# A change to a kernel

A Trainium2 kernel in raw Bass. Each change is traced through the code before it is run; then its result is given, and at the end why.

## The inputs

From the reference program:

~~~python
D_MODEL = 2048
BATCH = 1
SEQ = 256
DEPTH = 2
GRID_W = 64
A_HEAD_DIM = 128
A_WIDTH = D_MODEL // 2
A_HEADS = A_WIDTH // A_HEAD_DIM
HGRN_CHUNK = 64
B_WIDTH = D_MODEL // 2
B_GROUP_DIM = 128
B_GROUPS = B_WIDTH // B_GROUP_DIM
B_CHUNK = 128
IN0_COLS = 5 * A_WIDTH + 2 * B_WIDTH
MIX0_WIDTH = A_WIDTH + B_WIDTH
C_HEAD_DIM = 128
C_Q_HEADS = D_MODEL // C_HEAD_DIM
C_KV_HEADS = C_Q_HEADS // 4
C_GROUP = C_Q_HEADS // C_KV_HEADS
C_Q_BLOCK = 128
ROPE_THETA = 10000.0
IN1_COLS = (C_Q_HEADS + 2 * C_KV_HEADS) * C_HEAD_DIM
MIX1_WIDTH = C_Q_HEADS * C_HEAD_DIM
D_FF = 5632
CONV_W = 3
N_EVEN = (DEPTH + 1) // 2
N_ODD = DEPTH // 2
ALPHA = (2.0 * DEPTH) ** 0.25
BETA = (8.0 * DEPTH) ** -0.25
LN_EPS = 1e-5
RMS_EPS = 1e-6
DEPTH_2 = 1
D_RNN = 2048
RNN_BLOCKS = 16
RNN_BLOCK_W = D_RNN // RNN_BLOCKS
CONV_W_2 = 4
LRU_C = 8.0
HEAD_DIM = 128
HEADS_PER_GROUP = 8
DILATED_GROUPS = ((128, 1), (512, 4), (2048, 16))
N_GROUPS = len(DILATED_GROUPS)
ATTN_BLOCK = 128
def setup_inputs(seed=0):
    out = dict(first_inputs(seed))
    for name, value in second_inputs(seed + 1).items():
        if name != "x":
            out[name + "_2"] = value
    return out
def setup_inputs(seed=0):
    import zlib
    import numpy as np
    out = dict(_drawn_inputs(seed))
    spreads = {}
    factors = {'hgrn_lb_table': 4.589,
     'hgrn_norm_g': 8.0,
     'gmlp_ln_g': 8.0,
     'gmlp_ln_b': 8.0,
     'gmlp_bias': 8.0,
     'q_norm_g': 8.0,
     'k_norm_g': 8.0,
     'ffn_conv_b': 3.836,
     'b_rg_2': 8.0,
     'b_ig_2': 8.0,
     'ln_post_g_2': 3.938}
    for name, (base, spread) in spreads.items():
        noise = np.random.default_rng([zlib.crc32(name.encode()), seed]).standard_normal(out[name].shape)
        drawn = base * np.exp(spread * noise) if base else spread * noise
        out[name] = __import__('jax').numpy.asarray(drawn.astype(out[name].dtype))
    for name, factor in factors.items():
        out[name] = (out[name] * factor).astype(out[name].dtype)
    return out
~~~

## The kernel

This version passes the check below. Parts that the changes do not touch are left out, as marked.

~~~python
import math
from contextlib import ExitStack
import numpy as np
import concourse.bass as bass
from concourse import mybir
from concourse.alu_op_type import AluOpType as ALU
F32 = mybir.dt.float32
F32R = mybir.dt.float32r
I32 = mybir.dt.int32
ACT = mybir.ActivationFunctionType
AX = mybir.AxisListType.X
P = 128
T = 256
# ... lines 14 to 18 left out
HT = 1024 // P
CK, CF = 4, 4
CHUNK = CK * CF * P
NRAW, NHI = 4, 3
# ... lines 23 to 34 left out
TASK0, CHUNK0, NTASK, NCHUNK_OF = {}, {}, {}, {}
# ... lines 36 to 40 left out
NCHUNKS = _c
# ... lines 42 to 52 left out
FEEDS = {"mix0_out": ("up0", 0), "down0": ("attn_in", 1), "attn_out": ("up1", 2), "down1": ("rnn_in", 3)}
FED_BY = {nxt: (name, occ) for name, (nxt, occ) in FEEDS.items()}
PARS = [("hgrn_lb_table", 3 * HT), ("hgrn_norm_g", HT),
# ... lines 56 to 59 left out
PAR0, _c = {}, 0
for _name, _n in PARS:
    PAR0[_name] = _c
    _c += _n
NPAR = _c
ROWS = ["ln1_g0", "ln1_b0", "ln2_g0", "ln2_b0", "ln1_g1", "ln1_b1", "ln2_g1", "ln2_b1", "ln_pre", "ln_post"]
CONS = [("ident", P), ("seg_start", T), ("fw_mask", 4 * P), ("bw_mask", 4 * P),
# ... lines 67 to 69 left out
CON0, _c = {}, 0
for _name, _n in CONS:
    CON0[_name] = _c
    _c += _n
NCON = _c
def program(nc, d):
    ctx = ExitStack()
    with ctx:
        base = (nc.sbuf_base + 63) // 64 * 64
        at = [base]
        def place(name, shape, dt=F32, offset=None):
            size = 4 * int(np.prod(shape[1:]))
# ... lines 82 to 84 left out
            return nc.alloc_sbuf_tensor_at(name, shape, dt, offset=offset)
        raw0 = at[0]
        raw = place("w_raw", [P, NRAW, CHUNK])
        wlo = place("w_lo", [P, NRAW, CHUNK], F32R, raw0)
        whi = place("w_hi", [P, NHI, CHUNK], F32R)
# ... lines 90 to 98 left out
        par = place("par", [P, NPAR])
        ident = place("ident", [P, P])
        ones = place("ones", [P, P])
        eps = place("eps", [P, 8])
        lbs = place("lower_bound", [P, 4 * HT])
# ... lines 104 to 109 left out
        def over(start, pieces):
            out, o = [], start
            for shape in pieces:
                names[0] += 1
                out.append(place(f"over{names[0]}", shape, F32, o))
                o += (4 * int(np.prod(shape[1:])) + 31) // 32 * 32
            return out, o
        acc = ctx.enter_context(nc.psum_tensor("acc", [P, 8, 2 * T], F32))
        (gpad, vpad, gconv, vconv), end = over(W0, [[P, 4, T + 2], [P, 4, T + 2], [P, 4, T], [P, 4, T]])
        assert end <= W0 + WSIZE
        (_, etmp), end = over(W0, [[P, 5 * T], [P, 4, T]])
# ... lines 121 to 130 left out
        (pre_squares,), _ = over(U0, [[P, 2, DM]])
        (last_squares,), _ = over(U0 + 4 * 32 * T, [[P, 2, DM]])
        (y_tok,), _ = over(U0 + 4 * 48 * T, [[P, 2, DM]])
        (post_row,), _ = over(U0 + 4 * 80 * T, [[P, DM]])
        def sem(name):
            return ctx.enter_context(nc.semaphore(name))
# ... lines 137 to 142 stand in the diff
        x_landed = [sem("x_landed%d" % q) for q in range(4)]
        par_landed = sem("par_landed")
        con_landed = sem("con_landed")
        consts_ready = sem("consts_ready")
        lb_exp = sem("lb_exp")
        lb_max = sem("lb_max")
        x_hi = sem("x_hi")
        z_landed = sem("z_landed")
        rows_landed = sem("rows_landed")
        pre_landed = sem("pre_landed")
        post_landed = sem("post_landed")
        block_done = sem("block_done")
        ln_var = sem("ln_var")
        ln_std = sem("ln_std")
        ln_shift = sem("ln_shift")
        tok_norm = sem("tok_norm")
        x_tok = sem("x_tok")
        turned = sem("turned")
        z_norm = sem("z_norm")
        squares = sem("squares")
        out_ready = sem("out_ready")
        out_stored = sem("out_stored")
        block = ctx.enter_context(nc.Block())
        on = [name for name, _, _ in STAGES]
        def col(name, i=0, n=1):
            return par[:, bass.ds(PAR0[name] + i, n)]
# ... lines 169 to 174 left out
        def cast_chunk(act, n):
            act.wait_ge(raw_landed[n % NRAW], 16 * (n // NRAW + 1))
            if n >= NHI:
                act.wait_ge(chunk_used, n - NHI + 1)
            act.activation(whi[:, n % NHI, :], raw[:, n % NRAW, :], ACT.Copy).then_inc(weights_hi, 1)
        def split_chunk(dve, n):
# ... lines 181 to 186 stand in the diff
            for i in range(NTASK[name] // 2):
                for t in range(per):
                    for c in range(1, nch):
# ... lines 190 to 199 stand in the diff
                                piece(eng, n + 3)
                            if not (last or evicts) and after_task:
                                after_task(i, t, TASK0[name] + i * per + t, n)
        def multiply(pe, name, moving, ready=None, extra=None, banks_read=None, before_k=None, by_token=()):
            per, nch = 2, NCHUNK_OF[name]
            for i in range(NTASK[name] // 2):
                for t in range(per):
                    pe.wait_ge(acc_free, TASK0[name] + i * per + t + 1)
                    if banks_read:
                        banks_read(i, t)
                    for c in range(nch):
                        n = CHUNK0[name] + i * (per * nch) + t * nch + c
                        if extra:
# ... lines 213 to 223 stand in the diff
                        first = before_k and isinstance(i, int) and (i, t) == (0, 0)
                        if first and c == nch - 1:
                            for kk in range(CK):
                                before_k(CK * c + kk)
                        for f, kk in places:
# ... lines 229 to 234 stand in the diff
                            if k == 0:
                                nc.tensor.matmul(*both, start=True, stop=False)
                                last = nc.tensor.matmul(*rest, start=False, stop=False)
                            else:
                                nc.tensor.matmul(*rest, start=False, stop=False)
                                last = nc.tensor.matmul(*both, start=False,
                                                        stop=(k == CK * nch - 1))
                        last.then_inc(chunk_used, 1)
        def token_chunk(c, n, bank0, nch):
            for kk in range(CK):
                k = CK * c + kk
                at0 = kk * CF * P
                hi, lo = whi[:, n % NHI, at0:at0 + CF * P], wlo[:, n % NRAW, at0:at0 + CF * P]
                for b in range(2):
                    dst = acc[:, bank0 + b, :]
                    x_hi_b, x_lo_b = (xhl[:, k, x0 + b * P:x0 + (b + 1) * P] for x0 in (0, T))
                    nc.tensor.matmul(dst, x_hi_b, hi, start=(k == 0), stop=False)
                    nc.tensor.matmul(dst, x_hi_b, lo, start=False, stop=False)
                    last = nc.tensor.matmul(dst, x_lo_b, hi, start=False, stop=(k == CK * nch - 1))
            return last
        def multiply_by_token(pe, name, moving, ready=None, banks_read=None):
            per, nch = 2, NCHUNK_OF[name]
            for i in range(NTASK[name] // 2):
                for t in range(per):
# ... lines 259 to 265 stand in the diff
                        pe.wait_ge(weights_split, n + 1)
                        if c < nch - 1:
                            places = [(b, kk) for kk in range(CK) for b in range(2)]
# ... lines 269 to 285 stand in the diff
            return hid[:, k, a:b]
        def ready_from(name):
            def ready(pe, c):
                pe.wait_ge(moving_ready, READY0[name] + c + 1)
            return ready
        def halves(bank):
            return acc[:, bank, :].rearrange("p (h n) -> p n h", h=2)
        def read_out(dst, bank):
            return nc.vector.tensor_reduce(dst, halves(bank), AX, ALU.add)
        def dve_store(first_tile):
            def after(i, t, task, n):
                nc.vector.wait_ge(chunk_used, n + 1)
                for f in range(CF):
# ... lines 299 to 301 left out
        def keep_clock(pe, n):
            for _ in range(n):
# ... lines 304 to 306 left out
        def lo_part(dve, q, src, count, dst=None):
            dst = xhl[:, 4 * q:4 * q + 4, :] if dst is None else dst
            dve.wait_ge(x_hi, count)
            nc.vector.tensor_tensor(dst[:, :, T:2 * T], src, dst[:, :, 0:T].bitcast(F32), ALU.subtract)\
                .then_inc(moving_ready, 1)
        def hi_part(act, q, src, dst=None):
            dst = xhl[:, 4 * q:4 * q + 4, :] if dst is None else dst
            nc.scalar.activation(dst[:, :, 0:T], src, ACT.Copy).then_inc(x_hi, 1)
        def wait_block(eng, name, q, b, n):
            if b == 0:
                eng.wait_ge(block_done, BLOCK0[name] + q + 1)
            else:
                eng.wait_ge(chunk_used, n + 1)
        def part(b, at0, n):
            return z[:, b, at0:at0 + n]
        def affine(dve, b, at0, n):
            zp = part(b, at0, n)
            dve.scalar_tensor_tensor(zp, zp, moments[:, b, 0:1], row_g[:, at0:at0 + n], ALU.subtract, ALU.mult)
            dve.drain()
            return dve.scalar_tensor_tensor(zp, zp, rst[:, b:b + 1], row_b[:, at0:at0 + n], ALU.mult, ALU.add)
        def group_cols(g):
            return GROUPS[g][0] * P, GROUPS[g][1] * P
        def group_affine(dve, nxt, g, b):
            at0, n = group_cols(g)
            if nxt == "rnn_in":
                o = dve.scalar_tensor_tensor(u_tok[:, b, at0:at0 + n], part(b, at0, n), rst[:, b:b + 1],
                                             pre_row[:, at0:at0 + n], ALU.mult, ALU.mult)
            elif g < 2:
                o = affine(dve, b, at0, n)
            else:
                zp = part(b, at0, n)
                dve.wait_ge(tok_norm, 6 * FED_BY[nxt][1] + 2 * (g - 2) + b + 1)
                dve.tensor_tensor(zp, zp, row_g[:, at0:at0 + n], ALU.mult)
                dve.drain()
                o = dve.tensor_tensor(zp, zp, row_b[:, at0:at0 + n], ALU.add)
            if b:
                o.then_inc(x_tok, 1)
        def group_norm(act, occ, g, b):
            zp = part(b, *group_cols(g))
            act.wait_ge(ln_shift, 2 * occ + b + 1)
# ... lines 347 to 354 left out
        def dve_store_half(hf):
            by_feature = dve_store(dil_tile(0, 0) if hf == 0 else None)
            def after(i, t, task, n):
# ... lines 358 to 361 left out
                dve.wait_ge(chunk_used, n + 1)
                first = dil_tile(hf, 2 * i + t)
                if (i, t) in V_BY_TOKEN:
                    for b in range(2):
                        o = dve.tensor_copy(flat(tiles(first + 2 * b, 2)), acc[:, 4 * t + b, :])
                else:
                    for f in range(CF):
# ... lines 369 to 371 left out
        def dve_residual(name):
            occ = FEEDS[name][1]
            def after(i, t, task, n):
# ... lines 375 to 377 left out
                for b in range(2):
# ... lines 379 to 381 left out
                    if b:
                        o.then_inc(acc_free, 1)
                    dve.drain()
                    dve.bn_stats(stats[:, b, q, :], zp)
# ... lines 386 to 394 stand in the diff
                        else:
                            dve_shift(dve, b)
                            group_affine(dve, FEEDS[name][0], 0, b)
            return after
# ... lines 399 to 403 left out
        def pair_lo(dve, nxt, j):
            dve.wait_ge(x_hi, READY0[nxt] + j + 1)
            dst = xhl[:, 2 * j:2 * j + 2, :]
            dve.tensor_tensor(dst[:, :, T:2 * T], pair_ps(j), dst[:, :, 0:T].bitcast(F32), ALU.subtract)               .then_inc(moving_ready, 1)
        def pair_hi(act, nxt, j):
            act.wait_ge(turned, NPAIR * FED_BY[nxt][1] + j + 1)
            act.activation(xhl[:, 2 * j:2 * j + 2, 0:T], pair_ps(j), ACT.Copy).then_inc(x_hi, 1)
        def group_turn(pe, nxt, g):
            src = u_tok if nxt == "rnn_in" else z
            k0, n = GROUPS[g]
            pe.wait_ge(x_tok, NGROUP * FED_BY[nxt][1] + g + 1)
            for k in range(k0, k0 + n):
                for b in range(2):
                    o = pe.transpose(acc[:, 4 + k // 2 % 4, (k % 2) * T + b * P:(k % 2) * T + (b + 1) * P],
                                     src[:, b, k * P:(k + 1) * P], ident[:])
                if k % 2:
                    o.then_inc(turned, 1)
        def turn_before(pe, nxt):
            def before_k(k):
                if k in TURN_BEFORE:
                    group_turn(pe, nxt, TURN_BEFORE[k])
                if k % 2 == 0:
                    pe.wait_ge(moving_ready, READY0[nxt] + k // 2 + 1)
            return before_k
        def norm_pe(pe, nxt):
            keep_clock(pe, 16)
            group_turn(pe, nxt, 0)
        def norm_dve(dve, name):
            nxt = FEEDS[name][0]
            if name == "down1":
# ... lines 434 to 437 left out
                group_affine(dve, nxt, 0, 0)
                group_affine(dve, nxt, 0, 1)
            group_affine(dve, nxt, 1, 0)
            pair_lo(dve, nxt, 0)
            group_affine(dve, nxt, 1, 1)
# ... lines 443 to 448 stand in the diff
                group_affine(dve, nxt, 3, b)
            split_chunk(dve, CHUNK0[nxt] + 2)
        def norm_act(act, name):
            nxt, occ = FEEDS[name]
            def root(b):
# ... lines 454 to 459 stand in the diff
                    for q in range(4):
                        act.wait_ge(z_norm, 4 * b + q + 1)
                        act.activation(pre_squares[:, b, 512 * q:512 * q + 512], part(b, 512 * q, 512), ACT.Square,
                                       accum_out=parts[:, b, q:q + 1]).then_inc(squares, 1)
# ... lines 464 to 466 left out
            if norms:
                group_norm(act, occ, 2, 0)
            pair_hi(act, nxt, 0)
            if norms:
                for g, b in ((2, 1), (3, 0), (3, 1)):
                    group_norm(act, occ, g, b)
            pair_hi(act, nxt, 1)
            if norms:
                for b in range(2):
                    group_norm(act, occ, 4, b)
            for j in (2, 3):
                pair_hi(act, nxt, j)
            cast_chunk(act, CHUNK0[nxt] + 2)
        def first_act(name, between):
            def run(i, t, c):
                if isinstance(i, int) and (i, t) == (0, 0) and c < 3:
                    for j in (2 * c + 2, 2 * c + 3):
                        pair_hi(nc.scalar, name, j)
                    if name == "rnn_in" and c == 1:
                        nc.scalar.dma_start(w_gates[:], d["w_gates"]).then_inc(ru["con"], 16)
                    if name == "attn_in" and c == 1:
                        for dst, cn, n in ((cos1, "rope1_cos", T), (sin1, "rope1_sin", T)):
                            nc.scalar.dma_start(dst[:], d["con"][:, CON0[cn]:CON0[cn] + n]).then_inc(at_["con"], 16)
# ... lines 490 to 510 left out
        def load_row(act, dst, row, landed):
            act.dma_start(dst, d["rows"][row:row + 1, :].partition_broadcast(P)).then_inc(landed, 16)
        def tail_act(name):
            occ = FEEDS[name][1]
            def run(i, t, c):
                act = nc.scalar
                if (i, t, c) == (0, 1, 1):
                    if name.startswith("down"):
                        act.wait_ge(hid_ready, (int(name[4]) + 1) * FG + 1)
                    load_row(act, row_g[:], 2 * occ, rows_landed)
                    load_row(act, row_b[:], 2 * occ + 1, rows_landed)
                if name == "down1" and (i, t, c) == (1, 1, 9):
                    act.wait_ge(chunk_used, CHUNK0[name] + 3 * NCHUNK_OF[name] + 8)
# ... lines 524 to 527 left out
        gate_conv = sem("gate_conv")
        val_conv = sem("val_conv")
        gate_silu = sem("gate_silu")
        hid_ready = sem("hid_ready")
        def conv(layer, pad, out, i, val, tiles):
            dve = nc.vector
            w0 = PAR0["ffn_conv_w"] + layer * 3 * 2 * FT + val * FT
            b0 = PAR0["ffn_conv_b"] + layer * 2 * FT + val * FT
            def c(first, f):
                return par[:, bass.ds(first + i * 4 + f, 1)]
# ... lines 538 to 546 left out
        def dve_pad(i, t, task, n):
            nc.vector.wait_ge(chunk_used, n + 1)
            for f in range(CF):
# ... lines 550 to 578 left out
        def pool_hidden(layer):
            pool = nc.gpsimd
            for i in loop(pool, FG):
# ... lines 582 to 587 left out
                pool.tensor_tensor(hid[:, bass.ds(i * 4, 4), T:2 * T], vconv[:],
                                   hid[:, bass.ds(i * 4, 4), 0:T].bitcast(F32), ALU.subtract)\
# ... lines 590 to 594 left out
        F0, V0, I0, UU0, Q0, G0, K0, L0 = 0, 2 * HT, 3 * HT, 4 * HT, 5 * HT, 6 * HT, 7 * HT, 9 * HT
        VT0, IT0, QT0, GT0 = V0 // 4, I0 // 4, Q0 // 4, G0 // 4
        (qmid, prob, state, decay, bwm), end = over(
            X0, [[P, 2, 4, T], [P, 2, 8, P], [P, 2, 4 * 3, P], [P, 2 * HT, NSEG], [P, 4, P]])
        assert end <= X0 + 4 * MT * 2 * T
        osq = u[:, V0:V0 + HT, :]
        (_, seg1, fwm), end = over(W0, [[P, 2 * T + 3 * T + 8 * T], [P, T], [P, 4, P]])
        assert end <= W0 + WSIZE
        (_, gm_bias, gm_ws), _ = over(W0, [[P, 5 * T], [P, HT * P], [P, HT, P]])
        (gm_row_g, gm_row_b), end = over(U0 + 4 * Q0 * T, [[P, HT * P], [P, HT * P]])
# ... lines 605 to 610 left out
        hg = {n: sem("hg_" + n) for n in (
            "sig", "gate", "key", "log", "diff", "exp", "klast", "kmid", "ktok_ps", "ktok",
            "silu", "masks", "zeroed", "qdiff", "qexp", "qmid", "cumexp", "qcum", "kv_ps", "state", "score_ps", "prob",
            "out_ps", "out", "sq", "ms_ps", "rn", "done")}
        gm = {n: sem("gm_" + n) for n in ("rows", "var", "std", "norm", "con", "out_ps", "done")}
        def pcol(name, off=0):
            return par[:, PAR0[name] + off:PAR0[name] + off + 1]
        def flat(x):
            return x.rearrange("p a n -> p (a n)")
        def utile(first, n, i):
            return u[:, bass.ds(i * n + first, n), :]
        def tiles(first, n=4):
            return u[:, first:first + n, :]
        def segs(t3):
            return t3.rearrange("p a (s c) -> p (a s) c", c=SEG)
        def seg_point(t3, point):
            n = t3.shape[1] * NSEG
            return segs(t3)[:, :, point:point + 1].to_broadcast([P, n, SEG])
        POINTS = ((SEG // 2 - 1, SEG - 1), (SEG // 2, 0))
# ... lines 630 to 636 stand in the diff
                act.wait_ge(acc_free, j + 3)
                act.activation(tiles(F0 + 4 * j), tiles(F0 + 4 * j), ACT.Sigmoid).then_inc(hg["sig"], 1)
            if c == 1 and task == 2:
                for dst, row in ((gm_row_g, "gmlp_ln_g"), (gm_row_b, "gmlp_ln_b")):
                    act.dma_start(dst[:], d[row].partition_broadcast(P)).then_inc(gm["rows"], 16)
# ... lines 642 to 644 left out
            if c == 2 and 0 <= task - 3 < 4:
                k = task - 3
                act.wait_ge(hg["ktok_ps"], k + 1)
                for b in range(2):
                    o = act.activation(flat(tiles(L0 + 4 * k + 2 * b, 2)), acc[:, b0 + b, :], ACT.Copy)
# ... lines 650 to 653 left out
            if c == 3 and 0 <= task - 2 < 4:
                k = task - 2
                act.wait_ge(hg["diff"], k + 1)
                act.activation(tiles(L0 + 4 * k), tiles(L0 + 4 * k), ACT.Exp)
# ... lines 658 to 660 left out
            if c == 1 and task == 8:
                act.wait_ge(hg["kmid"], 4)
                act.dma_start(gm_ws[:], d["gmlp_ws"]).then_inc(gm["con"], 16)
                act.dma_start(gm_bias[:], d["gmlp_bias"].partition_broadcast(P)).then_inc(gm["con"], 16)
            if c == 1 and GT0 <= j < GT0 + 2:
                act.wait_ge(acc_free, j + 3)
                act.activation(tiles(4 * j), tiles(4 * j), ACT.Silu).then_inc(hg["silu"], 1)
# ... lines 668 to 673 stand in the diff
                dve.tensor_tensor(row(0), row(1), row(2), ALU.add)
                dve.drain()
                dve.tensor_tensor(row(0), row(0), row(3), ALU.add)
                dve.drain()
                dve.reciprocal(row(0), row(0))
                dve.drain()
                dve.tensor_tensor(row(0), row(0), row(1), ALU.mult)
                dve.drain()
                dve.tensor_scalar(row(1), row(0), -1.0, 1.0, ALU.mult, ALU.add)
# ... lines 683 to 688 stand in the diff
                dve.drain()
                f = tiles(F0 + 4 * k)
                dve.tensor_tensor(segs(tiles(L0 + 4 * k)), seg_point(f, POINTS[k // 2][1]), segs(f), ALU.subtract)
            if c == 2 and 0 <= j < 4:
                dve.wait_ge(hg["sig"], j + 1)
                for m in range(4 * j, 4 * j + 4):
                    h = m % HT
                    o = dve.tensor_scalar(u[:, F0 + m, :], u[:, F0 + m, :], lbs[:, HT + h:HT + h + 1],
                                          lbs[:, h:h + 1], ALU.mult, ALU.add)
                o.then_inc(hg["gate"], 1)
            if c == 2 and 0 <= k < 4:
# ... lines 700 to 702 left out
                dve.tensor_tensor(segs(etmp[:]), seg_point(f, POINTS[k // 2][0]), segs(f), ALU.subtract)\
# ... lines 704 to 709 left out
            if c in (2, 3) and task == 6:
# ... lines 711 to 717 left out
                dve.scalar_tensor_tensor(vb, vb, moments[:, b, 0:1], gm_row_g[:], ALU.subtract, ALU.mult)
# ... lines 719 to 722 left out
            if c in (1, 2) and task == 11:
                if c == 1:
                    dve.wait_ge(gm["con"], 32)
# ... lines 726 to 732 left out
                for b in banks:
                    o = dve.tensor_tensor(flat(tiles(UU0 + 2 * b, 2)), flat(tiles(UU0 + 2 * b, 2)),
                                          acc[:, b0 + b, :], ALU.mult)
                if c == 2:
                    o.then_inc(gm["done"], 1)
        def dve_store_in(i, t, task, n):
# ... lines 739 to 742 left out
            dve.wait_ge(chunk_used, n + 1)
# ... lines 744 to 751 left out
        def hgrn_in_pool(pool):
            for task in range(1, 6):
# ... lines 754 to 758 left out
                if 0 <= k < 4:
                    pool.drain()
                    pool.wait_ge(hg["exp"], k + 1)
                    pool.tensor_tensor(tiles(L0 + 4 * k), tiles(L0 + 4 * k), tiles(K0 + 4 * k), ALU.mult)\
# ... lines 763 to 766 left out
        def hgrn_in_pe(i, t, c):
            pe, task, b0 = nc.tensor, 2 * i + t, 4 * (1 - t)
            k = task - 3
            if c == 2 and 0 <= k < 4:
                pe.wait_ge(acc_free, task + 2)
                if k == 0:
                    pe.wait_ge(con_landed, 48)
# ... lines 774 to 780 left out
            if c == 1 and task == 11:
                pe.wait_ge(acc_free, task + 2)
                pe.wait_ge(gm["con"], 32)
                pe.wait_ge(gm["norm"], 1)
                for m in range(HT):
                    for n in range(2):
                        dst = acc[:, b0 + m // 2, (m % 2) * T + n * P:(m % 2) * T + (n + 1) * P]
                        o = pe.matmul(dst, v_block(n)[:, m * P:(m + 1) * P], gm_ws[:, m, :], start=True, stop=True)
                o.then_inc(gm["out_ps"], 1)
        def hgrn_in_read(i, t):
# ... lines 791 to 793 left out
            if task == 12:
                pe.wait_ge(gm["done"], 1)
# ... lines 796 to 803 left out
        def hgrn_act(act):
            act.wait_ge(acc_free, TASK0["mix0_out"] + 2)
            act.dma_start(flat(bwm[:]), d["con"][:, CON0["bw_mask"]:CON0["bw_mask"] + 4 * P]).then_inc(hg["masks"], 16)
# ... lines 807 to 830 left out
            act.wait_ge(hg["done"], 1)
            hi_part(act, 0, tiles(Q0))
        def hgrn_dve(dve):
# ... lines 834 to 875 left out
            for b in range(2):
# ... lines 877 to 882 left out
                dve.tensor_tensor(tiles(Q0 + 4 * b), tiles(Q0 + 4 * b), tiles(G0 + 4 * b), ALU.mult)\
                   .then_inc(hg["done"], 1)
            lo_part(dve, 0, tiles(Q0), READY0["mix0_out"] + 3)
        def hgrn_take(dve, g):
            dve.wait_ge(hg["qcum"], g + 1)
            dve.wait_ge(hg["out_ps"], g + 1)
            dve.tensor_copy(flat(tiles(Q0 + 2 * g, 2)), acc[:, 7 * (g % 2), :]).then_inc(hg["out"], 1)
        def hgrn_pool(pool):
            hgrn_in_pool(pool)
            pool.wait_ge(chunk_used, CHUNK0["mix0_out"])
# ... lines 893 to 899 left out
        def hgrn_pe(pe):
# ... lines 901 to 920 left out
            for g in range(NG):
# ... lines 922 to 930 left out
                for hh in range(2):
                    o0, bank = hh * T, 7 * (g % 2)
# ... lines 933 to 956 left out
        at_ = {n: sem("at_" + n) for n in (
# ... lines 958 to 972 left out
        def flat(x):
            return x.rearrange("p a n -> p (a n)")
# ... lines 975 to 996 left out
        def norm_turn_dve(i, t, c):
# ... lines 998 to 1004 left out
            elif c == 3:
                dve.drain()
                dve.wait_ge(at_["con"], 32)
# ... lines 1008 to 1029 left out
        def attn_act(act):
# ... lines 1031 to 1035 left out
            for n in range(NUNIT + 1):
# ... lines 1037 to 1045 left out
                if n:
# ... lines 1047 to 1052 left out
                    act.activation(xhl[:, 2 * m:2 * m + 2, 0:T],
                                   acc[:, 6 + m % 2, :].rearrange("p (h n) -> p h n", h=2), ACT.Copy)\
                       .then_inc(x_hi if m % 2 else at_["hi"], 1)
        def attn_dve(dve):
            for n in range(NUNIT + 2):
# ... lines 1058 to 1075 left out
                if n >= 2:
# ... lines 1077 to 1079 left out
                    else:
                        dve.wait_ge(at_["hi"], m // 2 + 1)
                    dst = xhl[:, 2 * m:2 * m + 2, :]
                    o = dve.tensor_tensor(dst[:, :, T:2 * T], acc[:, 6 + m % 2, :].rearrange("p (h n) -> p h n", h=2),
                                          dst[:, :, 0:T].bitcast(F32), ALU.subtract)
                    o.then_inc(moving_ready if m % 2 else at_["lo"], 1)
        def attn_pool(pool):
            pool.wait_ge(at_["con"], 32)
# ... lines 1088 to 1090 left out
        def attn_pe(pe):
# ... lines 1092 to 1108 left out
            for n in range(NUNIT):
# ... lines 1110 to 1120 left out
                if n >= 2:
                    if n % 2:
                        pe.wait_ge(moving_ready, READY0["attn_out"] + n // 2)
                    else:
                        pe.wait_ge(at_["lo"], n // 2)
# ... lines 1126 to 1134 left out
        ru = {n: sem("ru_" + n) for n in ("con", "abs", "e", "cols", "conv", "ps", "sig", "tanh", "bsq",
                                          "sqrt", "silu", "done")}
        NSP, TMP = 0, MT
        def rnn_act(i, t, c):
# ... lines 1139 to 1148 left out
            if c == 1 and 0 <= q < 4:
                act.wait_ge(ru["ps"], q + 1)
                for f in range(4):
                    m, bank = 4 * q + f, 4 * (1 - t) + f
# ... lines 1153 to 1165 left out
            if c == 2 and task == 5:
                for dst, cn, n in ((cos2[:], "rope2_cos", T), (sin2[:], "rope2_sin", T), (mask0[:], "dil_mask0", 3 * P),
                                   (mask1[:], "dil_mask1", 3 * T)):
                    act.dma_start(dst, d["con"][:, CON0[cn]:CON0[cn] + n]).then_inc(dl["con"], 16)
# ... lines 1170 to 1202 left out
        def rnn_dve(i, t, c):
# ... lines 1204 to 1243 left out
            for q in {6: (0, 1), 7: (2,), 8: (3,)}.get(task, ()):
                if c == 3:
                    dve.drain()
                    dve.wait_ge(ru["silu"], q + 1)
                    dve.tensor_tensor(four(UX0, q), four(R0, q), four(UG0, q), ALU.mult).then_inc(ru["done"], 1)
        def rnn_pe(i, t, c):
            pe, q = nc.tensor, 2 * i + t - 2
            if c == 1 and 0 <= q < 4:
                if q == 0:
                    pe.wait_ge(ru["con"], 16)
# ... lines 1254 to 1285 left out
        dl = {n: sem("dl_" + n) for n in ("con", "swap", "cos", "turned", "score_ps", "max", "exp", "prob",
                                          "ptok_ps", "ptok", "out_ps", "out", "silu", "gated")}
        DIL_DURING = ("half1", "gates")
        def dil_act(hf, i, t, c):
# ... lines 1290 to 1295 left out
            if c == 3 and w < 4:
                bank = 4 * (1 - t)
# ... lines 1298 to 1306 left out
        def dil_dve(hf, i, t, c):
            dve, w, bank = nc.vector, 2 * i + t, 4 * (1 - t)
            n = 4 * hf + w
            if c == 1 and 1 <= w <= 4:
                dve.wait_ge(dl["out_ps"], n)
                dve.tensor_copy(u[:, OD + n - 1, :], acc[:, bank + 3, 0:T]).then_inc(dl["out"], 1)
# ... lines 1313 to 1336 left out
        def dil_pe(hf):
            def extra(i, t, c):
                pe, w, bank = nc.tensor, 2 * i + t, 4 * (1 - t)
# ... lines 1340 to 1377 left out
        def dil_pool(hf):
            def run(pool):
                pool.wait_ge(dl["con"], 64)
# ... lines 1381 to 1423 left out
        gates_sig = sem("gates_sig")
        merged = sem("merged")
# ... lines 1426 to 1444 left out
        def rnn_split_act(i, t, c):
            if i == 0:
                if t == 0:
                    nc.scalar.wait_ge(chunk_used, CHUNK0["dil_out"])
# ... lines 1449 to 1454 left out
        def dve_gated(which):
            def after(i, t, task, n):
                dve, q = nc.vector, 2 * i + t
                dve.drain()
                dve.wait_ge(chunk_used, n + 1)
                dve.wait_ge(gates_sig, q + (1 if which else 5))
                for f in range(CF):
# ... lines 1462 to 1509 left out
                zp = part(b, 512 * q, 512)
                dve.scalar_tensor_tensor(zp, y_tok[:, b, 512 * q:512 * q + 512], rst[:, b:b + 1], zp,
                                         ALU.mult, ALU.add).then_inc(out_ready, 1)
        FIRST_TILE = {"mix0_in": 0, "attn_in": 0, "rnn_in": 0, "half0": D0, "half1": D0 - 16, "gates": GR}
# ... lines 1514 to 1521 stand in the diff
                    sp.dma_start(raw[:, s, :], wd[bass.ds(i * NRAW + s, 1)].squeeze(0)).then_inc(raw_landed[s], 16)
            for b in range(2):
                for q in range(4):
                    sp.wait_ge(out_ready, 4 * b + q + 1)
                    sp.dma_start(d["out"][:, b, 512 * q:512 * q + 512], part(b, 512 * q, 512)).then_inc(out_stored, 16)
            sp.wait_ge(out_stored, 128)
        @block.gpsimd
        def _(pool):
# ... lines 1530 to 1533 left out
                    hgrn_pool(pool)
                elif name == "attn_in":
                    attn_pool(pool)
                elif name.startswith("half"):
                    dil_pool(int(name[4]))(pool)
# ... lines 1539 to 1559 stand in the diff
                    def tail_between(i, t, c):
                        if name == "mix0_out" and (i, t, c) == (0, 0, 1):
                            act.wait_ge(hg["done"], 2)
                            hi_part(act, 1, tiles(Q0 + 4))
                        tail(i, t, c)
                    drive(act, name, cast_chunk, None, between=tail_between, hold=True)
                    norm_act(act, name)
                elif name.startswith("up"):
                    drive(act, name, cast_chunk, act_silu(int(name[2])), between=first_act(name, None))
                elif name == "gates":
                    drive(act, name, cast_chunk, None, between=gates_act)
                    gates_act(4, 0, 1)
                elif name == "dil_out":
                    drive(act, name, cast_chunk, None, between=rnn_split_act)
                    load_row(act, post_row[:], 9, post_landed)
                elif name == "rnn_out":
                    drive(act, name, cast_chunk, None, between=merge_act)
                    merge_act(2, 0, 1)
                elif name == "last_out":
                    drive(act, name, cast_chunk, act_last)
                elif name == "mix0_in":
                    drive(act, name, cast_chunk, None, between=hgrn_in_act)
                elif name == "attn_in":
                    drive(act, name, cast_chunk, None, between=first_act(name, norm_turn_act))
                elif name == "rnn_in":
                    drive(act, name, cast_chunk, None, between=first_act(name, rnn_act))
                elif name == "half0":
                    drive(act, name, cast_chunk, None, between=turn_act(0))
                elif name == "half1":
# ... lines 1589 to 1592 left out
                    drive(act, name, cast_chunk, None, between=half1_act)
                else:
                    drive(act, name, cast_chunk, None)
# ... lines 1596 to 1601 left out
        @block.vector
        def _(dve):
            dve.memset(ones[:], 1.0)
            dve.memset(eps[:, 0:1], LN_EPS)
            dve.memset(eps[:, 1:2], RMS_EPS).then_inc(acc_free, 2)
# ... lines 1607 to 1626 stand in the diff
                        if name.startswith("down") and (i, t, c) == (0, 0, 1):
                            last_value(FG - 1, 1, range(2))
                            last_value(FG - 1, 2, range(2, 4))
                        if name == "mix0_out" and (i, t, c) == (0, 0, 1):
                            lo_part(dve, 1, tiles(Q0 + 4), READY0[name] + 4)
                    drive(dve, name, split_chunk, dve_residual(name), between=residual_between, hold=True)
                    norm_dve(dve, name)
                elif name.startswith("up"):
                    between, value = dve_conv(int(name[2]))
                    drive(dve, name, split_chunk, dve_pad, between=first_dve(name, between))
                    last_value = value
                elif name == "gates":
                    drive(dve, name, split_chunk, dve_store(FIRST_TILE[name]), between=gates_dve)
                elif name == "dil_out":
                    drive(dve, name, split_chunk, dve_gated(0), between=rnn_split_dve)
                elif name == "rnn_out":
                    drive(dve, name, split_chunk, dve_gated(1), between=merge_dve)
                    merge_dve(2, 0, 2)
# ... lines 1645 to 1651 stand in the diff
                elif name == "rnn_in":
                    drive(dve, name, split_chunk, dve_store(FIRST_TILE[name]), between=first_dve(name, rnn_dve))
                elif name == "half0":
                    drive(dve, name, split_chunk, dve_store_half(0), between=turn_dve(0))
                elif name == "half1":
# ... lines 1657 to 1660 left out
                    drive(dve, name, split_chunk, dve_store_half(1), between=half1_dve)
                else:
                    drive(dve, name, split_chunk, dve_store(FIRST_TILE[name]))
# ... lines 1664 to 1667 left out
                elif name == "rnn_in":
                    rnn_dve(4, 0, 3)
                    dve.wait_ge(dl["con"], 64)
        @block.tensor
        def _(pe):
            for name in on:
# ... lines 1674 to 1679 left out
                elif name == "mix0_out":
                    multiply_by_token(pe, name, lambda k, a, b: xhl[:, (k + HT) % MT, a:b], ready_from(name),
# ... lines 1682 to 1706 left out
def constants():
    out = np.zeros((P, NCON), np.float32)
    p, t = np.arange(P), np.arange(T)
    def put(name, a):
        a = np.asarray(a, np.float32).reshape(P, -1)
        out[:, CON0[name]:CON0[name] + a.shape[1]] = a
    put("ident", np.eye(P))
    put("seg_start", np.tile((t % SEG != 0), (P, 1)))
    same = p[:, None] // SEG == p[None, :] // SEG
    put("fw_mask", np.tile(same & (p[:, None] <= p[None, :]), (1, 4)))
# ... lines 1717 to 1743 left out
def kernel(**inputs):
# ... lines 1745 to 1764 left out
    par = np.concatenate([a[name].reshape(-1, P) for name, _ in PARS])
# ... lines 1766 to 1787 left out
~~~

## The check

Each version is built for the chip and then run in the instruction-level simulator with its race detector on. The run must end, and the outputs must be finite and agree with the reference within bounds. A version can fail by a data race, a semaphore race, a deadlock, NaN or inf, wrong values, a read of memory that it has not written, or a refusal by the build. The simulator fills memory that was never written with NaN and refuses most reads of bytes that still belong to an earlier tile.

## Change 1, to the kernel above

~~~diff
--- before.py
+++ after.py
@@ -137,6 +137,9 @@
         raw_landed = [sem("raw_landed%d" % j) for j in range(NRAW)]
         weights_hi = sem("weights_hi")
         weights_split = sem("weights_split")
+        half_landed = [sem("half_landed0"), sem("half_landed1")]
+        half_hi = sem("half_hi")
+        half_split = sem("half_split")
         chunk_used = sem("chunk_used")
         acc_free = sem("acc_free")
         moving_ready = sem("moving_ready")
@@ -181,6 +184,19 @@
             dve.wait_ge(weights_hi, n + 1)
             dve.tensor_tensor(wlo[:, n % NRAW, :], raw[:, n % NRAW, :], whi[:, n % NHI, :].bitcast(F32),
                               ALU.subtract).then_inc(weights_split, 1)
+        def half_of(n, h):
+            at0 = h * (CHUNK // 2)
+            return [w[:, n % depth, at0:at0 + CHUNK // 2] for w, depth in ((raw, NRAW), (whi, NHI), (wlo, NRAW))]
+        def cast_halves(act, n):
+            for h, landed, done in ((0, half_landed[n], half_hi), (1, raw_landed[n], weights_hi)):
+                src, hi, _ = half_of(n, h)
+                act.wait_ge(landed, 16)
+                act.activation(hi, src, ACT.Copy).then_inc(done, 1)
+        def split_halves(dve, n):
+            for h, landed, done in ((0, half_hi, half_split), (1, weights_hi, weights_split)):
+                src, hi, lo = half_of(n, h)
+                dve.wait_ge(landed, n + 1)
+                dve.tensor_tensor(lo, src, hi.bitcast(F32), ALU.subtract).then_inc(done, 1)
         def drive(eng, name, piece, after_task, between=None, hold=False):
             per, nch = 2, NCHUNK_OF[name]
             evicts = eng is nc.vector
@@ -190,10 +206,10 @@
                         n = CHUNK0[name] + i * (per * nch) + t * nch + c
                         if between:
                             between(i, t, c)
-                        if n + 2 < NCHUNKS:
+                        last = t == 1 and i == NTASK[name] // 2 - 1
+                        if not (last and hold and c == nch - 1) and n + 2 < NCHUNKS:
                             piece(eng, n + 2)
                         if c == nch - 1:
-                            last = t == 1 and i == NTASK[name] // 2 - 1
                             if (last or evicts) and after_task:
                                 after_task(i, t, TASK0[name] + i * per + t, n)
                             if not (last and hold) and n + 3 < NCHUNKS:
@@ -213,11 +229,13 @@
                             extra(i, t, c)
                         if t == 0 and ready:
                             ready(pe, c)
-                        pe.wait_ge(weights_split, n + 1)
+                        pe.wait_ge(half_split if n < 2 else weights_split, n + 1)
                         if isinstance(i, int) and (i, t) in by_token:
                             token_chunk(c, n, 4 * t, nch).then_inc(chunk_used, 1)
                             continue
-                        if c < nch - 1:
+                        if n < 2:
+                            places = [(2 * h + f, kk) for h in range(2) for kk in range(CK) for f in range(2)]
+                        elif c < nch - 1:
                             places = [(f, kk) for kk in range(CK) for f in range(CF)]
                         else:
                             places = [(f, kk) for f in range(CF) for kk in range(CK)]
@@ -229,6 +247,8 @@
                             bank, k = 4 * t + f, CK * c + kk
                             if first and c < nch - 1 and f == 0:
                                 before_k(k)
+                            if n < 2 and (f, kk) == (2, 0):
+                                pe.wait_ge(weights_split, n + 1)
                             w0 = (f * CK + kk) * P
                             both = (acc[:, bank, :], whi[:, n % NHI, w0:w0 + P], moving(k, 0, 2 * T))
                             rest = (acc[:, bank, 0:T], wlo[:, n % NRAW, w0:w0 + P], moving(k, 0, T))
@@ -259,7 +279,8 @@
                     pe.wait_ge(acc_free, TASK0[name] + i * per + t + 1)
                     if banks_read:
                         banks_read(i, t)
-                    for c in range(nch):
+                    last = t == 1 and i == NTASK[name] // 2 - 1
+                    for c in range(nch - 2 if last else nch):
                         n = CHUNK0[name] + i * (per * nch) + t * nch + c
                         if t == 0 and ready:
                             ready(pe, c)
@@ -269,17 +290,28 @@
                         else:
                             places = [(b, kk) for b in range(2) for kk in range(CK)]
                         for b, kk in places:
-                            bank, k = 4 * t + b, CK * c + kk
-                            at0 = kk * CF * P
-                            w_hi, w_lo = whi[:, n % NHI, at0:at0 + CF * P], wlo[:, n % NRAW, at0:at0 + CF * P]
-                            x_hi_b, x_lo_b = (moving(k, x0 + b * P, x0 + (b + 1) * P) for x0 in (0, T))
-                            nc.tensor.matmul(acc[:, bank, :], x_hi_b, w_hi, start=(k == 0), stop=False)
-                            nc.tensor.matmul(acc[:, bank, :], x_hi_b, w_lo, start=False, stop=False)
-                            last = nc.tensor.matmul(acc[:, bank, :], x_lo_b, w_hi, start=False,
-                                                    stop=(k == CK * nch - 1))
-                            if k == CK * nch - 1 and b == 0:
-                                last.then_inc(block_done, 1)
-                        last.then_inc(chunk_used, 1)
+                            o = token_products(moving, n, b, 4 * t + b, kk, CK * c + kk, nch)
+                        o.then_inc(chunk_used, 1)
+                    if last:
+                        for b in range(2):
+                            for c in (nch - 2, nch - 1):
+                                n = CHUNK0[name] + i * (per * nch) + t * nch + c
+                                if b == 0:
+                                    pe.wait_ge(weights_split, n + 1)
+                                for kk in range(CK):
+                                    o = token_products(moving, n, b, 4 * t + b, kk, CK * c + kk, nch)
+                                if b == 1:
+                                    o.then_inc(chunk_used, 1)
+        def token_products(moving, n, b, bank, kk, k, nch):
+            at0 = kk * CF * P
+            w_hi, w_lo = whi[:, n % NHI, at0:at0 + CF * P], wlo[:, n % NRAW, at0:at0 + CF * P]
+            x_hi_b, x_lo_b = (moving(k, x0 + b * P, x0 + (b + 1) * P) for x0 in (0, T))
+            nc.tensor.matmul(acc[:, bank, :], x_hi_b, w_hi, start=(k == 0), stop=False)
+            nc.tensor.matmul(acc[:, bank, :], x_hi_b, w_lo, start=False, stop=False)
+            o = nc.tensor.matmul(acc[:, bank, :], x_lo_b, w_hi, start=False, stop=(k == CK * nch - 1))
+            if k == CK * nch - 1 and b == 0:
+                o.then_inc(block_done, 1)
+            return o
         def x_moving(k, a, b):
             return xhl[:, k, a:b]
         def hid_moving(k, a, b):
@@ -386,9 +418,8 @@
                     if q == 3:
                         dve.drain()
                         dve.bn_aggr(moments[:, b, :], stats[:, b].rearrange("p q s -> p (q s)")).then_inc(ln_var, 1)
-                if q == 3:
-                    dve.wait_ge(rows_landed, 16 * (2 * occ + 2))
-                    for b in range(2):
+                        if b == 0:
+                            dve.wait_ge(rows_landed, 16 * (2 * occ + 2))
                         dve_rstd(dve, 2 * occ + b + 1, b)
                         if name == "down1":
                             dve_pre_affine(dve, b)
@@ -443,6 +474,7 @@
             group_affine(dve, nxt, 2, 0)
             pair_lo(dve, nxt, 1)
             group_affine(dve, nxt, 2, 1)
+            split_chunk(dve, CHUNK0[nxt] + 1)
             for j in (2, 3):
                 pair_lo(dve, nxt, j)
             for b in range(2):
@@ -454,6 +486,7 @@
                 act.wait_ge(ln_var, 2 * occ + b + 1)
                 act.activation(std[:, b:b + 1], moments[:, b, 1:2], ACT.Sqrt, bias=eps[:, 0:1]).then_inc(ln_std, 1)
             root(0)
+            cast_chunk(act, CHUNK0[nxt] + 1)
             root(1)
             if name == "down1":
                 for b in range(2):
@@ -630,7 +663,8 @@
         def hgrn_in_act(i, t, c):
             act, task, b0 = nc.scalar, 2 * i + t, 4 * (1 - t)
             j = task - 1
-            if c == 1 and task == 0:
+            if c == 3 and task == 0:
+                act.wait_ge(par_landed, 16)
                 act.wait_ge(lb_max, 1)
                 act.activation(lbs[:, HT:4 * HT], lbs[:, HT:4 * HT], ACT.Exp).then_inc(lb_exp, 1)
             if c == 1 and 0 <= j < 4:
@@ -668,6 +702,17 @@
         def hgrn_in_dve(i, t, c):
             dve, task, b0 = nc.vector, 2 * i + t, 4 * (1 - t)
             j, k = task - 1, task - 2
+            if c == 2 and task == 0:
+                dve.wait_ge(par_landed, 16)
+                tab = lambda r: par[:, PAR0["hgrn_lb_table"] + r * HT:PAR0["hgrn_lb_table"] + (r + 1) * HT]
+                row = lambda r: lbs[:, r * HT:(r + 1) * HT]
+                dve.tensor_tensor(row(0), tab(0), tab(1), ALU.max)
+                dve.drain()
+                dve.tensor_tensor(row(0), row(0), tab(2), ALU.max)
+                dve.drain()
+                for r in range(3):
+                    o = dve.tensor_tensor(row(r + 1), tab(r), row(0), ALU.subtract)
+                o.then_inc(lb_max, 1)
             if c == 1 and task == 1:
                 row = lambda r: lbs[:, r * HT:(r + 1) * HT]
                 dve.wait_ge(lb_exp, 1)
@@ -683,6 +728,8 @@
                 dve.drain()
             if c == 1 and 0 <= k < 4:
                 way = slice(None) if k < 2 else slice(None, None, -1)
+                if k == 0:
+                    dve.wait_ge(con_landed, 48)
                 dve.wait_ge(hg["log"], k + 1)
                 for m in range(4 * k, 4 * k + 4):
                     dve.tensor_tensor_scan(u[:, F0 + m, way], seg1[:], u[:, F0 + m, way], 0.0, ALU.mult, ALU.add)
@@ -1514,8 +1561,16 @@
         @block.sync
         def _(sp):
             wd = d["weights"]
-            for n in range(NRAW):
-                sp.dma_start(raw[:, n, :], wd[n]).then_inc(raw_landed[n], 16)
+            for q in range(NRAW):
+                sp.dma_start(tiles(L0 + 4 * q), d["x"][:, 4 * q:4 * q + 4, :]).then_inc(x_landed[q], 16)
+                if q < 2:
+                    for h, landed in enumerate((half_landed[q], raw_landed[q])):
+                        sp.dma_start(half_of(q, h)[0], wd[q][:, h * (CHUNK // 2):(h + 1) * (CHUNK // 2)]).then_inc(landed, 16)
+                else:
+                    sp.dma_start(raw[:, q, :], wd[q]).then_inc(raw_landed[q], 16)
+            sp.dma_start(par[:], d["par"]).then_inc(par_landed, 16)
+            for dst, cn, n in ((ident[:], "ident", P), (seg1[:], "seg_start", T), (flat(fwm[:]), "fw_mask", 4 * P)):
+                sp.dma_start(dst, d["con"][:, CON0[cn]:CON0[cn] + n]).then_inc(con_landed, 16)
             with sp.Fori(1, NCHUNKS // NRAW) as i:
                 for s in range(NRAW):
                     sp.wait_ge(chunk_used, i * NRAW + s - (NRAW - 1))
@@ -1539,21 +1594,12 @@
         @block.scalar
         def _(act):
             for q in range(4):
-                act.dma_start(tiles(L0 + 4 * q), d["x"][:, 4 * q:4 * q + 4, :]).then_inc(x_landed[q], 16)
-            act.dma_start(par[:], d["par"]).then_inc(par_landed, 16)
-            def con(dst, name, n, s):
-                dst = dst if len(dst.shape) == 2 else flat(dst)
-                act.dma_start(dst, d["con"][:, CON0[name]:CON0[name] + n]).then_inc(s, 16)
-            for dst, name, n in ((ident[:], "ident", P), (seg1[:], "seg_start", T), (fwm[:], "fw_mask", 4 * P)):
-                con(dst, name, n, con_landed)
-            for q in range(4):
                 act.wait_ge(x_landed[q], 16)
                 hi_part(act, q, tiles(L0 + 4 * q))
-                if q == 0:
-                    cast_chunk(act, 0)
-            for n in (1, 2):
-                cast_chunk(act, n)
-            act.wait_ge(par_landed, 16)
+                if q < 2:
+                    cast_halves(act, q)
+                if q == 2:
+                    cast_chunk(act, 2)
             for name in on:
                 if name in FEEDS:
                     tail = tail_act(name)
@@ -1607,20 +1653,10 @@
             dve.memset(eps[:, 2:3], 0.0).then_inc(hid_ready, 1)
             for q in range(4):
                 lo_part(dve, q, tiles(L0 + 4 * q), q + 1)
-                if q == 0:
-                    split_chunk(dve, 0)
-            for n in (1, 2):
-                split_chunk(dve, n)
-            dve.wait_ge(par_landed, 16)
-            tab = lambda r: par[:, PAR0["hgrn_lb_table"] + r * HT:PAR0["hgrn_lb_table"] + (r + 1) * HT]
-            row = lambda r: lbs[:, r * HT:(r + 1) * HT]
-            dve.tensor_tensor(row(0), tab(0), tab(1), ALU.max)
-            dve.drain()
-            dve.tensor_tensor(row(0), row(0), tab(2), ALU.max)
-            dve.drain()
-            for r in range(3):
-                o = dve.tensor_tensor(row(r + 1), tab(r), row(0), ALU.subtract)
-            o.then_inc(lb_max, 1)
+                if q < 2:
+                    split_halves(dve, q)
+                if q == 2:
+                    split_chunk(dve, 2)
             for name in on:
                 if name in FEEDS:
                     def residual_between(i, t, c):
@@ -1645,7 +1681,6 @@
                 elif name == "last_out":
                     drive(dve, name, split_chunk, dve_last)
                 elif name == "mix0_in":
-                    dve.wait_ge(con_landed, 48)
                     drive(dve, name, split_chunk, dve_store_in, between=hgrn_in_dve)
                 elif name == "attn_in":
                     drive(dve, name, split_chunk, dve_store(FIRST_TILE[name]), between=first_dve(name, norm_turn_dve))
~~~

### Trace

1. Hunks in order.
- Four semaphores: `half_landed[0..1]`, `half_hi`, `half_split`.
- `half_of`, `cast_halves` and `split_halves` work on 1024-element halves of `raw`/`wlo`/`whi`.
- `drive`: a held stage skips `piece(eng, n + 2)` at its last chunk.
- `multiply`: chunks 0 and 1 wait on `half_split`, then on `weights_split` before (f, kk) = (2, 0).
- `multiply_by_token`: the last task runs its last two chunks block-major; `token_products` is factored out.
- `dve_residual`: statistics tail moves inside the b loop.
- `norm_dve` and `norm_act`: gain chunk CHUNK0[nxt]+1.
- `hgrn_in_act` and `hgrn_in_dve`: lower-bound work, `par_landed` and `con_landed` waits move in.
- SP takes the initial loads of x, `par` and constants; the ACT and DVE prologues shrink.

2. Half loads. CHUNK = 4·4·128 = 2048, so the halves are 0:1024 and 1024:2048. SP loads half 0 of chunk 0 with `half_landed[0]` and half 1 with `raw_landed[0]`, 16 each, one DMA per semaphore. ACT waits for 16, casts half 0 (`half_hi` = 1), then half 1 (`weights_hi` = 1); chunk 1 gives 2 and 2. DVE waits `half_hi >= n + 1`, then `weights_hi >= n + 1`, so each subtraction follows its own cast. `wlo` lies on `raw` at `raw0`; is the in-place write of half 0 a race with the cast or DMA of half 1? The byte ranges are disjoint. Later, chunk 4 waits `raw_landed[0]` at 16·(4//4+1) = 32: one 16 from the second half, one from the reload, so the count agrees.

3. Reload of raw slot 0. SP waits `chunk_used >= 4 + 0 - 3 = 1`. PE reaches that increment only after `half_split >= 1` and `weights_split >= 1`, each of which follows the cast that read `raw`. Both halves are ordered before the reload.

4. PE on chunks 0 and 1. `w0 = (f * CK + kk) * P`: f = 0, 1 covers 0..1023, f = 2, 3 covers 1024..2047. `places` runs h = 0: (0,0),(1,0),(0,1)...(1,3), then (2,0), where `pe.wait_ge(weights_split, n + 1)` stands before the operands are used. Within a bank kk rises 0..3, so k = 0 comes first with `start=True`. nch = 2048/512 = 4, so the stop chunk (c = 3) is not among them. If task (0,0) were in `by_token`, `token_chunk` would read the second half after only the first wait. `F0 = 0` with sigmoids on tasks 0 to 3 makes task 0 a feature-major gate tile; V starts at tile 16, task 4. The `by_token` argument of this stage is in left-out lines.

5. ACT/DVE prologue. ACT: x quarter 0, halves of 0, quarter 1, halves of 1, quarter 2, chunk 2, quarter 3. DVE: `lo_part` waits `x_hi` 1..4 in the same interleave. `weights_hi` and `weights_split` reach 3, the count before `drive`, whose c starts at 1 with n = 1 and piece 3. PE's chunk 0 needs `moving_ready` +1 and `half_split` 1; both come early. No cycle.

6. Removed waits. ACT lost `par_landed`; it now stands at c = 3, task 0, before Exp. DVE lost `par_landed`; it now stands at c = 2, task 0, before `tab` is read. nch = 4 makes both trips exist. DVE at c = 2 sets `lb_max`; ACT at c = 3 waits for it; DVE at task 1, c = 1 waits `lb_exp`. ACT's c = 1 and c = 2 pieces (chunks 3 and 4) wait only on `chunk_used` 1 and 2, so nothing circles. The `max` chain keeps a `drain()` at each dependence. Does DVE read `seg1` before 48? Its first printed use is `tensor_tensor_scan` at task 2, c = 1, with the wait at k == 0. PE has its own `con_landed` wait at k == 0. Pool's reads of constants are partly left out.

7. Held stages in `drive`. Let N = CHUNK0[nxt]. At the last task c = nch-2, n = N-2, piece N runs; at c = nch-1 the skipped piece is N+1. `cast_chunk(act, CHUNK0[nxt] + 1)` and the matching split supply exactly that, before N+2 at the end. `weights_hi` and `weights_split` stay in order, with no repeat or gap.

8. Block-major tail on PE. With nch = 4, the ordinary loop handles N-4 and N-3; the tail handles N-2 and N-1. At b = 0 it waits `weights_split` N-1 and N. Cast of N-1 needs `chunk_used >= N-3`; cast of N needs `>= N-2`. Both are reached by the ordinary loop. `block_done` is set at b = 0, k = 15; `chunk_used` becomes N-1 after N-2's b = 1 products and N after N-1's. Slot reuse: cast N+1 writes `whi` slot (N+1)%3 = (N-2)%3 after `chunk_used >= N-1`, when both blocks have read N-2. SP's chunk N+2 into slot (N-2)%4 waits N-1 as well. For down1 (nch = 11), `tail_act` at c = 9 waits for 33+8 = 41 chunks, and the ordinary loop reaches 33+9 = 42. `ready` is needed only at t = 0, while the tail is t = 1. Start and stop per bank still fall at k = 0 and the final k.

9. Cross-engine order in the norm. DVE, b = 0: waits `block_done`, adds, aggregates (`ln_var`), then `dve_rstd` waits `ln_std` 2·occ+1. ACT: `root(0)` gives that with only `ln_var` needed. ACT then waits `chunk_used >= N-1` for the cast; PE reaches it without help from norm work, since its weights were split before. DVE goes on to b = 1, waiting `chunk_used` N; ACT `root(1)` follows. Closed without a cycle. DVE reads bank 4 while PE writes bank 5: different banks, which the Trainium skill's PSUM page allows.

10. Data in the earlier b = 0 tail. `group_affine(0, b=0)` changes z row b = 0, whose four `bn_stats` are complete; b = 1 touches other rows and `moments[:, 1]`. `rows_landed` is waited at b = 0, before either affine. For down1, `dve_pre_affine(0)` now runs while PE still reads `hid`. Its body is left out; `z_norm` and ACT's read of `part(b, ...)` show z as its output, and ACT's overlay `pre_squares` is written only after `root(1)`, hence after `chunk_used` N.

11. Position of the new split. PE's chunk N+1 waits `weights_split >= N+2` at its head. In `norm_dve` the split stands before `pair_lo` 2 and 3, which need turns issued by PE. Chunk N's own k = 0..3 needs pairs 0 and 1, whose `pair_lo` calls stand before the split. ACT casts N+1 before any `pair_hi`. No hang.

12. Legality. The new halves are ordinary SBUF slices on ACT and DVE, `wd[q][:, ...]` is a 2-D slice of the same operand, and `last` as a bool no longer shadows a matmul. The printed names reach about a hundred-odd semaphores, and four more look small against the 256 on the core, of which some are reserved.

13. Weighing. No fault followed to failure. The riskiest new access is the cast of chunk N+1 into the `whi` slot of N-2 while PE runs block-major; it is closed by `act.wait_ge(chunk_used, n - NHI + 1)` together with the increment placed at b == 1. The residue is left-out code: `dve_pre_affine`, Pool's constant reads, and `by_token`. The forecast is a pass.

Verdict before the run: it passes the check (chance of passing: 87 in 100).

### Result

The version passed the check. It also gave the right result on a Trainium2 chip.

## Why change 1 passed

A near version failed with a semaphore race:

~~~text
SemaphoreRace: Activation (I-357) waits for semaphore $106 half_landed >= 16, which can be met by SP (I-117) (incremented it to 16) and also by SP (I-120) (incremented it to 32): on hardware the wait may pass after either.
~~~

From that version to this one:

~~~diff
--- before.py
+++ after.py
@@ -138,5 +138,5 @@
         weights_hi = sem("weights_hi")
         weights_split = sem("weights_split")
-        half_landed = sem("half_landed")
+        half_landed = [sem("half_landed0"), sem("half_landed1")]
         half_hi = sem("half_hi")
         half_split = sem("half_split")
@@ -189,7 +189,7 @@
             return [w[:, n % depth, at0:at0 + CHUNK // 2] for w, depth in ((raw, NRAW), (whi, NHI), (wlo, NRAW))]
         def cast_halves(act, n):
-            for h, landed, done in ((0, half_landed, half_hi), (1, raw_landed[n], weights_hi)):
+            for h, landed, done in ((0, half_landed[n], half_hi), (1, raw_landed[n], weights_hi)):
                 src, hi, _ = half_of(n, h)
-                act.wait_ge(landed, 16 if h else 16 * n + 16)
+                act.wait_ge(landed, 16)
                 act.activation(hi, src, ACT.Copy).then_inc(done, 1)
         def split_halves(dve, n):
@@ -1565,5 +1565,5 @@
                 sp.dma_start(tiles(L0 + 4 * q), d["x"][:, 4 * q:4 * q + 4, :]).then_inc(x_landed[q], 16)
                 if q < 2:
-                    for h, landed in enumerate((half_landed, raw_landed[q])):
+                    for h, landed in enumerate((half_landed[q], raw_landed[q])):
                         sp.dma_start(half_of(q, h)[0], wd[q][:, h * (CHUNK // 2):(h + 1) * (CHUNK // 2)]).then_inc(landed, 16)
                 else:
~~~

The place where the near version broke is the landing of the first halves. SP issues the first half of chunk 0 and, without waiting, the first half of chunk 1. Now `half_landed[q]` gives each its own semaphore, and `cast_halves` waits `act.wait_ge(landed, 16)`, a value only that one DMA can supply.

In the near version both went to one `half_landed`, with waits at `16 * n + 16`. The message names the pair: Activation (I-357) waits for 16, which SP (I-117) meets by raising it to 16 and SP (I-120) by raising it to 32. On `half_landed` the near version has one wait for 16, the cast wait for chunk 0, and two increments, the first-half loads of chunks 0 and 1, so those are the instructions named.

The rule comes from the message, and the skill's DMA page supports it: a DMA's engines finish independently, so two in flight on one semaphore can fill a count before the earlier one has landed. ACT could then cast stale bytes on a chip; not run there for the near version.

`raw_landed[0]` also receives a second DMA, the reload, but that one is issued only after `sp.wait_ge(chunk_used, i * NRAW + s - (NRAW - 1))`, at 1. PE reaches that count only after the cast that waited for the first 16.

The trace in hindsight. The forecast was right. Step 2 decided it with "16 each, one DMA per semaphore", though it did not say why sharing would fail, and step 13 ranked another access as riskiest. One sentence of step 6 is false: chunks 3 and 4 "wait only on `chunk_used` 1 and 2". `cast_chunk` first waits `raw_landed[n % NRAW]`, at 16 for chunk 3 and 32 for chunk 4; the 32 needs the reload, which waits for `chunk_used` 1, so there is still no cycle. Steps 4, 6, 10 and 11 rested partly on left-out lines: `by_token`, Pool's constant reads, `dve_pre_affine` and `TURN_BEFORE`. The passing run found no fault there in the simulator, and the chip gave the right result.

To carry over. When a load is split and several DMAs are issued without a wait between them, check that no wait's count can be met before the DMA it stands for has landed: a semaphore per in-flight piece, a wait that orders the next issue after the earlier wait has passed or after the increments that it counts, or one wait for the sum of all of them, as `con_landed` at 48.
